# A change to a kernel

A Trainium2 kernel in raw Bass. Each change is traced through the code before it is run; then its result is given, and at the end why.

## The inputs

From the reference program:

~~~python
D_MODEL = 1024
BATCH = 1
SEQ = 256
DEPTH = 2
N_META = 16
D_MIX = D_MODEL
POOL_WIDTH = D_MIX // 4
POOL_WINDOWS = (2, 4, 8, 16)
POOL_GROUP = POOL_WIDTH // len(POOL_WINDOWS)
CONV_WIDTH = D_MIX // 4
CONV_K = 3
GLA_WIDTH = D_MIX // 2
GLA_HEADS = 4
GLA_DV = GLA_WIDTH // GLA_HEADS
GLA_DK = GLA_DV // 2
GLA_KW = GLA_HEADS * GLA_DK
GLA_GATE_RANK = 16
GLA_TAU = 16.0
GLA_CHUNK = 64
D_FF = 2816
FFN_RESID = 0.5
EPS = 1e-6
PROJ_SIZES = (POOL_WIDTH, CONV_WIDTH, CONV_WIDTH, CONV_WIDTH, GLA_KW, GLA_KW, GLA_WIDTH, GLA_GATE_RANK, GLA_WIDTH)
D_PROJ = sum(PROJ_SIZES)
kernel_name = 'hymba_pool_conv_gla_macaron_block'
_drawn_inputs = setup_inputs
def setup_inputs(seed: int = 0) -> dict:
    key = jax.random.key(seed)
    ks = jax.random.split(key, 22)
    f32 = jnp.float32
    nrm = lambda k, shape, s: jax.random.normal(k, shape, f32) * s
    gain = lambda k, shape: 1.0 + 0.02 * jax.random.normal(k, shape, f32)
    return {
        'x': nrm(ks[0], (BATCH, SEQ, D_MODEL), 1.0),
        'meta': nrm(ks[1], (N_META, D_MODEL), 1.0),
        'ffn1_pre': gain(ks[2], (DEPTH, D_MODEL)),
        'ffn1_post': gain(ks[3], (DEPTH, D_MODEL)),
        'ffn1_wg': nrm(ks[4], (DEPTH, D_MODEL, D_FF), D_MODEL ** -0.5),
        'ffn1_wu': nrm(ks[5], (DEPTH, D_MODEL, D_FF), D_MODEL ** -0.5),
        'ffn1_wd': nrm(ks[6], (DEPTH, D_FF, D_MODEL), D_FF ** -0.5),
        'mix_pre': gain(ks[7], (DEPTH, D_MODEL)),
        'mix_post': gain(ks[8], (DEPTH, D_MODEL)),
        'w_in': nrm(ks[9], (DEPTH, D_MODEL, D_PROJ), D_MODEL ** -0.5),
        'pool_w': nrm(ks[10], (DEPTH, len(POOL_WINDOWS), POOL_GROUP, POOL_GROUP), POOL_GROUP ** -0.5),
        'pool_scale': gain(ks[11], (DEPTH, POOL_WIDTH)),
        'conv_w': nrm(ks[12], (DEPTH, CONV_K, CONV_WIDTH), CONV_K ** -0.5),
        'gla_w2': nrm(ks[13], (DEPTH, GLA_GATE_RANK, GLA_KW), GLA_GATE_RANK ** -0.5),
        'gla_b2': nrm(ks[14], (DEPTH, GLA_KW), 0.01),
        'gla_norm': gain(ks[15], (DEPTH, GLA_WIDTH)),
        'w_out': nrm(ks[16], (DEPTH, D_MIX, D_MODEL), D_MIX ** -0.5),
        'ffn2_pre': gain(ks[17], (DEPTH, D_MODEL)),
        'ffn2_post': gain(ks[18], (DEPTH, D_MODEL)),
        'ffn2_wg': nrm(ks[19], (DEPTH, D_MODEL, D_FF), D_MODEL ** -0.5),
        'ffn2_wu': nrm(ks[20], (DEPTH, D_MODEL, D_FF), D_MODEL ** -0.5),
        'ffn2_wd': nrm(ks[21], (DEPTH, D_FF, D_MODEL), D_FF ** -0.5),
    }
def setup_inputs(seed=0):
    import zlib
    import numpy as np
    out = dict(_drawn_inputs(seed))
    spreads = {}
    factors = {'ffn1_post': 3.232,
     'mix_post': 2.691,
     'pool_scale': 12.181,
     'gla_b2': 8.0,
     'gla_norm': 13.593,
     'ffn2_pre': 4.072,
     'ffn2_post': 16.417}
    for name, (base, spread) in spreads.items():
        noise = np.random.default_rng([zlib.crc32(name.encode()), seed]).standard_normal(out[name].shape)
        drawn = base * np.exp(spread * noise) if base else spread * noise
        out[name] = __import__('jax').numpy.asarray(drawn.astype(out[name].dtype))
    for name, factor in factors.items():
        out[name] = (out[name] * factor).astype(out[name].dtype)
    return out
~~~

## The kernel

This version passes the check below. Parts that the changes do not touch are left out, as marked.

~~~python
from contextlib import ExitStack
import numpy as np
import concourse.bass as bass
from concourse import mybir
ALU = mybir.AluOpType
ACT = mybir.ActivationFunctionType
F32 = mybir.dt.float32
F32R = mybir.dt.float32r
I32 = mybir.dt.int32
U32 = mybir.dt.uint32
P = 128
NMETA = 16
# ... lines 13 to 17 left out
HEADS = 4
# ... lines 19 to 38 left out
def shape_constants(T):
# ... lines 40 to 42 left out
    for g, w in enumerate(POOL_WINDOWS):
        at = P + (g // 2) * T
        c[(g % 2) * 64:(g % 2) * 64 + 64, at:at + T] = 1.0 / np.minimum(t + 1, w)
    s, t = np.arange(P)[:, None] % 32, np.arange(32)[None, :]
    at = P + 2 * T
# ... lines 48 to 52 left out
def trunk(nc, x, meta, ffn1_pre, ffn1_post, ffn1_wg, ffn1_wu, ffn1_wd, mix_pre, mix_post, w_in,
# ... lines 54 to 56 left out
    T = SEQ + NMETA
    DEPTH = w_in.shape[0]
# ... lines 59 to 62 left out
    for layer in range(DEPTH):
        for kind in ("ffn1", "mix", "ffn2"):
            last = layer == DEPTH - 1
            phases.append(dict(
                kind=kind, layer=layer, u0=u0, b=len(phases),
# ... lines 68 to 72 left out
    NB = len(phases)
    def weights(ph):
        wg, wu, wd = (ffn1_wg, ffn1_wu, ffn1_wd) if ph["kind"] == "ffn1" else (ffn2_wg, ffn2_wu, ffn2_wd)
# ... lines 76 to 78 left out
    with ctx:
        def sb(name, shape, dt=F32):
            return ctx.enter_context(nc.sbuf_tensor(name, shape, dt))
        def sem(name):
            return ctx.enter_context(nc.semaphore(name))
# ... lines 84 to 94 left out
        w_glow = sb("w_glow", [P, DEPTH * KT, NMETA])
        ones = sb("ones", [P, T])
        par = sb("par", [P, P])
        r_pre = sb("r_pre", [P, T])
        eps = sb("eps", [P, 1])
        tables = sb("tables", [P, 32])
        w2 = sb("w2", [NMETA, DEPTH, 256])
# ... lines 102 to 107 stand in the diff
        stats = mean4[:, 0:24].rearrange("p (t n) -> p t n", t=2)
        moments, last_ms, last_rms, last_inv = (mean4[:, 24 + 4 * i:28 + 4 * i].rearrange("p (t n) -> p t n", t=2)
                                                for i in range(4))
        def mask(n, rows, cols):
            at = P + 2 * T + n * 32
            return cst[0:rows, at:at + cols].bitcast(U32)
        ffn_floats = 2 * FT * T + 8 * T
        PAD = 16
        mix_floats = (6 * 2 + 4 * 4 + 2 * HEADS + 4 + 2 + 8) * T + 1536 + 8 * 32 + 4 * TAIL + 2 * (2 + T) + 2 * T // BASE
# ... lines 117 to 139 left out
        la = place("la", [P, 2, T])
# ... lines 141 to 143 left out
        kd = place("kd", [P, 2, 2, T])
        v_tok = place("v_tok", [P, 3, 512])
        s_all = place("s_all", [P, 2, HEADS, T])
# ... lines 147 to 156 left out
        r_sq = g_out[:, 3, :]
        v_end = v_tok[:, 2, P:2 * P]
        inv_dec = lt
        c_b = lt
        y_head = v
        o_sq2 = kd
        f_flat = f[:, :, :].rearrange("p k t -> p (k t)")
        n_win = 2 * (PAD + T)
        pool_in, win_a, win_b = (f_flat[:, i * n_win:(i + 1) * n_win].rearrange("p (a t) -> p a t", a=2)
                                 for i in range(3))
        ps = ctx.enter_context(nc.psum_tensor("ps", [P, 8, 512], F32))
        raw_in = [sem(f"raw_in{i}") for i in range(RING)]
# ... lines 169 to 190 left out
        xh_ready = sem("xh_ready")
        xl_ready = sem("xl_ready")
        sq_ready = sem("sq_ready")
        ss_pre = sem("ss_pre")
        pre_root = sem("pre_root")
        pre_inv = sem("pre_inv")
        pre_bc = sem("pre_bc")
        r_pre_out = sem("r_pre_out")
        post_root = sem("post_root")
        post_inv = sem("post_inv")
        post_bc = sem("post_bc")
        eps_set = sem("eps_set")
        dve = sem("dve")
# ... lines 204 to 209 left out
        pair_out = sem("pair_out")
        sq_pair = sem("sq_pair")
        sq_used = sem("sq_used")
# ... lines 213 to 218 stand in the diff
        last_gain_in = sem("last_gain_in")
        tok_mm = sem("tok_mm")
        tok_ms = sem("tok_ms")
# ... lines 222 to 249 left out
        o_inv = sem("o_inv")
        og_done = sem("og_done")
        o_bc = sem("o_bc")
# ... lines 253 to 255 left out
        glow_out = sem("glow_out")
# ... lines 257 to 274 left out
        def load_rows(eng, name, src, per, landed):
# ... lines 276 to 280 left out
            eng.dma_start(par_rows[r0:r0 + DEPTH * per, :], by_tile).then_inc(landed, 16)
        def f32(ap):
            return ap.bitcast(F32)
        def quarters(x_, t0):
            return x_[:, t0:T].rearrange("p (j t) -> p j t", j=4)
# ... lines 286 to 289 left out
        def spread(ph_t0, n):
            w = (T - ph_t0) // 4
            src = ps[:, 4:8, 0:w]
            return src if n == 1 else src.unsqueeze(1).to_broadcast([P, n, 4, w])
# ... lines 294 to 398 left out
        def _(act):
# ... lines 400 to 409 left out
            def high(slot, n, arrived, free):
                act.wait_ge(raw_in[slot], arrived)
                act.wait_ge(unit_used, free)
                act.activation(w_hi[:, slot, 0:n], raw[:, slot, 0:n], ACT.Copy).then_inc(unit_hi, 1)
# ... lines 414 to 421 left out
            def pair_evac(blk, pair, bank, t0, sem_, count):
                src = ps[:, bank:bank + 2, 0:T - t0]
                mix = phases[blk]["kind"] == "mix"
                if pair < 3:
# ... lines 426 to 428 left out
                    act.activation(f[:, 2 * pair:2 * pair + 2, t0:T], src, ACT.Copy).then_inc(pair_out, 1)
# ... lines 430 to 437 left out
            def high_x(kk):
                act.wait_ge(h_ready, kk + 1)
                act.activation(x_hi[:, kk, :], h[:, kk, :], ACT.Copy, scale=col("ffn1_pre", 0, kk)).then_inc(xh_ready, 1)
            def first_high():
                tiles = lambda w: w[:, 0].rearrange("p (s n) -> p s n", s=2)[:, :, 512:1024]
                act.wait_ge(raw_in[0], 32)
                act.activation(tiles(w_hi), tiles(raw), ACT.Copy).then_inc(unit_hi, 1)
            def first_part(s_, arrived):
                act.wait_ge(arrived, 16)
                act.activation(w_hi[:, 0, 1024 * s_:1024 * s_ + 512], raw[:, 0, 1024 * s_:1024 * s_ + 512], ACT.Copy)\
# ... lines 448 to 464 left out
            for ph in phases:
                u0, layer, bnd, t0 = ph["u0"], ph["layer"], ph["b"], ph["t_in"]
                if bnd:
                    split_h(bnd, {"ffn1": "ffn1_pre", "mix": "mix_pre", "ffn2": "ffn2_pre"}[ph["kind"]], layer, t0)
                w4 = (T - t0) // 4
                act.wait_ge(ss_pre, bnd + 1)
                act.activation(mean4[:, 0:w4], ps[:, 4, 0:w4], ACT.Sqrt, bias=eps[:, :],
# ... lines 472 to 479 stand in the diff
                    fi = ph["f"]
                    def group(parity, ua, i4, i32, idx, dst, first=False):
                        high(ua % RING, UNIT, i32 + 32 * (ua // RING + 1), i4 + (ua + 1))
# ... lines 483 to 489 left out
                        act.activation(dst, up[:, parity, :, t0:T], ACT.Copy).then_inc(hid_hi_ready, 1)
# ... lines 491 to 496 left out
                    if bnd == NB - 1:
# ... lines 498 to 516 left out
                else:
                    m, t1 = ph["m"], ph["t_out"]
# ... lines 519 to 528 left out
                    def scores_out(j):
                        act.wait_ge(job_mm, JOBS * m + j + 1)
                        bank = job_bank(j)
                        if j < JOBS - 2:
                            bs = 2 * BASE << (j - 1)
                            hf = bs // 2
                            for o in range(0, P, bs):
                                src = ps[o:o + hf, bank:bank + 2, 0:4 * hf].rearrange("p r (g t) -> p r g t", g=4)
                                dst = s_all[o:o + hf, :, :, o + hf:o + bs].rearrange("p c (a r) t -> p r (c a) t", r=2)
                                last = act.activation(dst, src, ACT.Copy)
                        elif j == JOBS - 2:
                            last = act.activation(
                                s_all[:, 0, :, P:2 * P].rearrange("p (a r) t -> p r a t", r=2),
                                ps[:, bank:bank + 2, 0:2 * P].rearrange("p r (a t) -> p r a t", a=2), ACT.Copy)
                        else:
                            for c, at in ((0, 2 * P), (1, P)):
                                src = ps[:, bank:bank + 2, 2 * TAIL * c:2 * TAIL * (c + 1)]
                                last = act.activation(
                                    s_all[:, c, :, at:at + TAIL].rearrange("p (a r) t -> p r a t", r=2),
                                    src.rearrange("p r (a t) -> p r a t", a=2), ACT.Copy)
                        last.then_inc(act_out, 1)
                    act.wait_ge(r_pre_out, bnd + 1)
                    act.activation(r_sq, r_pre[:, :], ACT.Square).then_inc(r2_out, 1)
                    act.preload_act_table_set("natural_log_exp_and_others")
                    act.wait_ge(z_out, m + 1)
                    act.activation(lt[:, :, :], la[:, :, :], ACT.Abs).then_inc(lt_step, 1)
                    act.wait_ge(lt_step, 3 * m + 1)
                    act.activation(lt[:, :, :], lt[:, :, :], ACT.Exp, scale=-1.0).then_inc(lt_step, 1)
# ... lines 557 to 561 left out
                    act.activation(v[:, 0:2, :], ps[:, 6:8, 0:T], ACT.Copy)
                    act.activation(v_end[:, 0:64].rearrange("p (h t) -> p h t", h=2), ps[:, 6:8, T - 32:T],
                                   ACT.Copy).then_inc(v_out, 1)
# ... lines 565 to 568 left out
                    act.activation(v[:, 2:4, :], ps[:, 0:2, 0:T], ACT.Copy)
                    act.activation(v_end[:, 64:128].rearrange("p (h t) -> p h t", h=2), ps[:, 0:2, T - 32:T],
                                   ACT.Copy).then_inc(v_out, 1)
# ... lines 572 to 574 left out
                    for ch in range(2):
                        act.activation(v_tok[:, ch, :], ps[:, ch, :], ACT.Copy)
                    act.activation(v_tok[:, 2, 0:P], ps[:, 6, 0:P], ACT.Copy).then_inc(vt_out, 1)
# ... lines 578 to 586 left out
                    for o in range(0, P, 32):
                        last = act.activation(s_all[o:o + 32, :, :, o:o + 32].rearrange("p c (a r) t -> p r (c a) t", r=2),
                                              s_c[o:o + 32], ACT.Copy)
# ... lines 590 to 593 left out
                    def high_y(dst, src, **kw):
                        act.activation(dst, src, ACT.Copy, **kw).then_inc(y_hi, 1)
                    act.wait_ge(pool_mm, m + 1)
                    for a in range(2):
                        high_y(yq_hi[:, a, t1:T], ps[:, 2 + a, t1:T], scale=col("pool_scale", layer, a))
# ... lines 599 to 602 left out
                    for a in range(2):
                        act.wait_ge(y_ready, 6 * m + a + 1)
                        high_y(yq_hi[:, 2 + a, t1:T], c_cu[:, a, t1:T])
                    for p_ in range(2):
                        act.wait_ge(o_mm, 2 * m + p_ + 1)
                        act.activation(o_sq2[:, p_, :, t1:T], ps[:, 4 + 2 * p_:6 + 2 * p_, t1:T], ACT.Square)\
                           .then_inc(o_sq, 1)
                    act.wait_ge(o_sum, m + 1)
                    act.activation(la[:, 0, t1:T], ps[:, 3, t1:T], ACT.Sqrt, bias=eps[:, :], scale=1.0 / P)\
                       .then_inc(o_root, 1)
                    load_table(ACT.Silu)
                    for n in range(2):
                        act.wait_ge(m_evac, EVACS * m + OUT[("g0", "g1")[n]])
                        act.activation(g_out[:, 2 * n:2 * n + 2, t1:T], g_out[:, 2 * n:2 * n + 2, t1:T], ACT.Silu)\
                           .then_inc(g_silu, 1)
                        if n == 0:
                            ahead(12)
                    for a in range(4):
                        act.wait_ge(y_ready, 6 * m + a + 3)
                        high_y(x_hi[:, 4 + a, t1:T], y_head[:, a, t1:T])
                    ahead(13)
                    ahead(14)
                    load_table(ACT.Sqrt)
                    ahead(15)
                    for pair in range(2):
                        pair_evac(bnd, pair, 2 * pair, t1, unit_used, last_of(ph, 11))
                    ahead(16)
                    pair_evac(bnd, 2, 4, t1, half_done, m + 1)
                    pair_evac(bnd, 3, 6, t1, unit_used, last_of(ph, 13))
                t_end = ph["t_out"] if ph["kind"] == "mix" else t0
                act.wait_ge(ss_post, bnd + 1)
                w4 = (T - t_end) // 4
                act.activation(mean4[:, 0:w4], ps[:, 3, 0:w4], ACT.Sqrt, bias=eps[:, :],
                               scale=1.0 / D).then_inc(post_root, 1)
        @block.vector
        def _(v_):
# ... lines 639 to 649 left out
            def tok(r, a, t0):
                return r[:, t0:T].unsqueeze(1).to_broadcast([P, a, T - t0])
            def new_h(bnd, post, pre, layer, layer_pre, t0):
                def low_x(kk):
                    v_.wait_ge(xh_ready, 8 * bnd + kk + 1)
                    v_.scalar_tensor_tensor(x_lo[:, kk, t0:T], h[:, kk, t0:T], col(pre, layer_pre, kk),
                                            f32(x_hi[:, kk, t0:T]), ALU.mult, ALU.subtract).then_inc(xl_ready, 1)
# ... lines 657 to 662 left out
                def add(kk):
                    v_.wait_ge(dve, c[kk])
                    v_.scalar_tensor_tensor(h[:, kk, t0:T], f[:, kk, t0:T], col(post, layer, kk),
                                            h[:, kk, t0:T], ALU.mult, ALU.add).then_inc(h_ready, 1)
# ... lines 667 to 676 left out
                if phases[bnd]["kind"] == "mix":
                    v_.wait_ge(pre_inv, bnd + 1)
                    v_.wait_ge(glow_mm, phases[bnd]["m"] + 1)
                    w4 = T // 4
# ... lines 681 to 684 left out
                    last.then_inc(glow_out, 1)
                for kk in range(6, KT):
                    low_x(kk)
            def invert(root, count, done, t0):
                w4 = (T - t0) // 4
                v_.wait_ge(root, count)
                v_.reciprocal(root4[:, 0:w4], mean4[:, 0:w4]).then_inc(done, 1)
            def last_rows(u0):
# ... lines 693 to 708 left out
                for tt in range(2):
# ... lines 710 to 714 left out
                    v_.scalar_tensor_tensor(last_ms[:, tt, 0:1], moments[:, tt, 0:1], moments[:, tt, 0:1],
                                            moments[:, tt, 1:2], ALU.mult, ALU.add).then_inc(tok_ms, 1)
# ... lines 717 to 736 left out
            v_.memset(ones[:, :], 1.0).then_inc(ones_set, 1)
# ... lines 738 to 755 left out
            def low_x(kk):
                v_.wait_ge(xh_ready, kk + 1)
                v_.scalar_tensor_tensor(x_lo[:, kk, :], h[:, kk, :], col("ffn1_pre", 0, kk),
                                        f32(x_hi[:, kk, :]), ALU.mult, ALU.subtract).then_inc(xl_ready, 1)
# ... lines 760 to 777 left out
            invert(pre_root, 1, pre_inv, 0)
            POST = {"ffn1": "ffn1_post", "mix": "mix_post", "ffn2": "ffn2_post"}
            PRE = {"ffn1": "ffn1_pre", "mix": "mix_pre", "ffn2": "ffn2_pre"}
            for ph in phases:
                u0, layer, bnd, t0 = ph["u0"], ph["layer"], ph["b"], ph["t_in"]
                low_unit(u0 + 3, UNIT)
                if ph["kind"] != "mix":
                    fi = ph["f"]
                    def group(parity, ua, i4, idx, first=False):
                        low(ua % RING, UNIT, i4 + (ua + 1))
                        if first:
                            v_.wait_ge(r_pre_out, bnd + 1)
                        v_.wait_ge(unit_used, i4 + (ua + 2))
                        v_.wait_ge(hid_lo_ready, idx)
                        bank = 4 * parity
                        v_.tensor_tensor(gate[:, parity, :, t0:T], ps[:, bank:bank + 2, 0:T - t0],
                                         tok(r_pre, 2, t0), ALU.mult).then_inc(gate_ready, 1)
                        v_.tensor_tensor(up[:, parity, :, t0:T], ps[:, bank + 2:bank + 4, 0:T - t0],
                                         tok(r_pre, 2, t0), ALU.mult).then_inc(up_evac, 1)
# ... lines 797 to 802 left out
                    if bnd == NB - 1:
                        last_rows(u0)
                        continue
                    for pair in range(KT // 2):
                        last_pair = pair == KT // 2 - 1
                        for j in range(4):
# ... lines 809 to 811 left out
                            elif j < 3 and bnd < NB - 1:
                                low_unit(u, UNIT)
                        if bnd == 0 and pair == 1:
                            other_parameters()
                            v_.wait_ge(glow_in, 16 * DEPTH)
                            c0 = C["mix_pre"][0]
                            v_.tensor_tensor(w_glow[:, :, :], w_glow[:, :, :],
                                             par[:, c0:c0 + DEPTH * KT].unsqueeze(2).to_broadcast([P, DEPTH * KT, NMETA]),
                                             ALU.mult).then_inc(glow_ready, 1)
                    t_end = t0
                else:
                    m, t_end = ph["m"], ph["t_out"]
                    t1, tz = t_end, proj_from(ph, "cc")
# ... lines 825 to 862 left out
                    def k_decay(j):
# ... lines 864 to 868 left out
                        v_.tensor_tensor(keys(kd[:, j % 2]), keys(k), keys(d), ALU.mult).then_inc(k_dec, 1)
                    def take_scores(j):
# ... lines 871 to 875 left out
                        last = v_.copy_predicated(
                            s_c[:, :, :, :], mask(j, P, 32).unsqueeze(1).unsqueeze(1).to_broadcast([P, 2, 4, 32]), src)
                        if j < TAILED:
                            last = v_.copy_predicated(
                                s_last[:, :, :], mask(j, P, 32)[:, TAIL:32].unsqueeze(1).to_broadcast([P, 2, TAIL]),
                                ps[:, bank:bank + 2, P:P + TAIL])
                        last.then_inc(cp_out, 1)
                    def low_y(n, kk, src):
                        v_.wait_ge(y_hi, 8 * m + n)
                        hi, lo = (yq_hi, yq_lo) if kk < 4 else (x_hi, x_lo)
                        v_.tensor_tensor(lo[:, kk, t1:T], src, f32(hi[:, kk, t1:T]), ALU.subtract).then_inc(y_lo, 1)
                    def out_of_psum(name, dst, bank, used, by=r_pre):
                        ta = proj_from(ph, name)
                        v_.wait_ge(unit_used, last_of(ph, used))
                        v_.tensor_tensor(dst[:, :, ta:T], ps[:, bank:bank + 2, ta:T], tok(by, 2, ta), ALU.mult)\
                          .then_inc(m_evac, 1)
                    v_.wait_ge(z_mm, m + 1)
                    for a in range(2):
                        last = v_.tensor_scalar(la[:, a, :], ps[:, 4 + a, 0:T], col("gla_b2", layer, a),
                                                TAU * LOG_DECAY_MIN, ALU.add, ALU.max)
                    last.then_inc(z_out, 1)
                    v_.wait_ge(unit_used, last_of(ph, 1))
                    v_.scalar_tensor_tensor(q[:, :, t1:T], ps[:, 0:2, t1:T], 0.125, tok(r_pre, 2, t1), ALU.mult, ALU.mult)\
                      .then_inc(m_evac, 1)
                    v_.wait_ge(r2_out, m + 1)
                    out_of_psum("k", k[:, :, :], 2, 1, by=r_sq)
                    v_.wait_ge(lt_step, 3 * m + 3)
                    flat = lambda x_: x_[:, :, :].rearrange("p a t -> p (a t)")
                    c = mark(v_.scalar_tensor_tensor(flat(la), flat(la), 0.0, flat(lt), ALU.min, ALU.subtract))
                    v_.wait_ge(dve, c)
                    for a in range(2):
                        c = mark(v_.tensor_tensor_scan(b[:, a, :], ones[:, 0:T], la[:, a, :], 0.0, ALU.mult, ALU.add))
# ... lines 908 to 939 left out
                    for a in range(2):
                        v_.wait_ge(y_hi, 8 * m + a + 1)
                        v_.scalar_tensor_tensor(yq_lo[:, a, t1:T], ps[:, 2 + a, t1:T], col("pool_scale", layer, a),
                                                f32(yq_hi[:, a, t1:T]), ALU.mult, ALU.subtract).then_inc(y_lo, 1)
                    v_.wait_ge(m_evac, EVACS * m + OUT["cc"])
                    v_.wait_ge(unit_used, last_of(ph, 7))
                    v_.tensor_tensor(z_pad[:, :, 2 + tz:2 + T], ps[:, 0:2, tz:T], c_cu[:, :, tz:T], ALU.mult).then_inc(m_evac, 1)
                    v_.wait_ge(m_evac, EVACS * m + OUT["cu"])
                    for a in range(2):
                        c = mark(v_.tensor_scalar(c_cu[:, a, t1:T], z_pad[:, a, 2 + t1:2 + T], col("conv_w", layer, 4 + a),
                                                  None, ALU.mult))
                    for j in (1, 0):
                        for a in range(2):
                            v_.wait_ge(dve, c - 1)
                            c = mark(v_.scalar_tensor_tensor(c_cu[:, a, t1:T], z_pad[:, a, j + t1:j + T],
                                                             col("conv_w", layer, 2 * j + a), c_cu[:, a, t1:T],
                                                             ALU.mult, ALU.add))
                    for a in range(2):
                        v_.wait_ge(dve, c - 1 + a)
                        v_.tensor_tensor(c_cu[:, a, t1:T], c_cu[:, a, t1:T], c_b[:, a, t1:T], ALU.mult).then_inc(y_ready, 1)
                    ahead(10)
                    for a in range(2):
                        low_y(a + 3, 2 + a, c_cu[:, a, t1:T])
# ... lines 963 to 965 left out
                    v_.reciprocal(la[:, 1, t1:T], la[:, 0, t1:T]).then_inc(o_inv, 1)
                    def gated(a):
                        v_.wait_ge(g_silu, 2 * m + a // 2 + 1)
                        return v_.scalar_tensor_tensor(y_head[:, a, t1:T], ps[:, 4 + a, t1:T], col("gla_norm", layer, a),
                                                       g_out[:, a, t1:T], ALU.mult, ALU.mult)
                    gated(0)
                    gated(1)
                    out_of_psum("g1", g_out[:, 2:4, :], 0, 9)
                    gated(2)
                    gated(3).then_inc(og_done, 1)
                    v_.wait_ge(og_done, m + 1)
                    v_.wait_ge(o_bc, m + 1)
                    for a in range(4):
                        v_.tensor_tensor(y_head[:, a, t1:T], y_head[:, a, t1:T], ps[:, 4 + a, t1:T], ALU.mult)\
                          .then_inc(y_ready, 1)
                        if a > 0:
                            low_y(a + 4, 3 + a, y_head[:, a - 1, t1:T])
                    low_y(8, 7, y_head[:, 3, t1:T])
                    for j in range(12, 17):
                        ahead(j)
# ... lines 986 to 991 left out
                new_h(bnd + 1, POST[ph["kind"]], PRE[nx["kind"]], layer, nx["layer"], t_end)
        @block.gpsimd
        def _(pool):
# ... lines 995 to 1020 left out
            for ph in phases:
# ... lines 1022 to 1024 left out
                if ph["kind"] != "mix":
                    fi = ph["f"]
                    def group(parity, idx, dst_hi, dst_lo):
                        pool.wait_ge(silu_done, idx)
                        pool.wait_ge(up_evac, idx + 2)
                        pool.tensor_tensor(up[:, parity, :, t0:T], gate[:, parity, :, t0:T],
                                           up[:, parity, :, t0:T], ALU.mult).then_inc(hid_mul, 1)
# ... lines 1032 to 1101 left out
        def _(pe):
# ... lines 1103 to 1106 left out
            def unit(slot, count, view, k_list, m_list, bank, xs, t0, k_first, k_last, high=None, low=None,
                     m_sets=None, after=None, before_last=None, at=-1, between=None):
                pe.wait_ge(unit_lo, count)
                xh, xl = xs
                m_sets = m_sets or [m_list]
                def low_part(kk, kg, ms_):
                    pe.wait_ge(*low(kg))
# ... lines 1114 to 1117 left out
                for n, ms_ in enumerate(m_sets):
                    for kk, kg in enumerate(k_list):
# ... lines 1120 to 1122 left out
                        if high:
                            pe.wait_ge(*high(kg))
# ... lines 1125 to 1149 left out
            def add_tile(bank, src, t0, first, last):
                w4 = (T - t0) // 4
                for j in range(4):
                    ins = pe.matmul(ps[32 * j:32 * j + 32, bank, 0:w4], ones[:, 0:32],
                                    src[:, t0 + j * w4:t0 + (j + 1) * w4], start=first, stop=last)
                return ins
            def spread_roots(t0, done):
                w4 = (T - t0) // 4
                for j in range(4):
                    ins = pe.matmul(ps[:, 4 + j, 0:w4], ones[32 * j:32 * j + 1, 0:P], root4[32 * j:32 * j + 1, 0:w4],
                                    start=True, stop=True)
                ins.then_inc(done, 1)
            def sum_pairs(blk, t0):
                pe.wait_ge(sq_acc, blk + 1)
                if phases[blk]["kind"] == "mix":
                    pe.wait_ge(pair_out, 4 * blk + 2)
                add_tile(3, squares(blk, 0)[:, 0], t0, True, False)
                if phases[blk]["kind"] == "mix":
# ... lines 1168 to 1173 left out
                if n == 1:
                    last.then_inc(ss_post, 1)
            def opening(ph, view_of, t0):
                u0, bnd = ph["u0"], ph["b"]
                def first_token(mm):
                    return ph["t_out"] if ph["kind"] == "mix" and mm < 2 else t0
                def spread_pre():
                    pe.wait_ge(pre_inv, bnd + 1)
                    if ph["kind"] == "mix":
                        pe.wait_ge(glow_out, ph["m"] + 1)
                    spread_roots(t0, pre_bc)
                def decay_gate():
                    pe.wait_ge(r_pre_out, bnd + 1)
                    pe.wait_ge(mix_in, 48)
                    for a in range(2):
                        last = pe.matmul(ps[:, 4 + a, 0:T], w2[:, ph["layer"], a * P:(a + 1) * P], glow, start=True,
                                         stop=True)
                    last.then_inc(z_mm, 1)
                def with_low(j):
                    view = view_of((u0 + j) % RING)
                    for kk in range(4):
                        kg = 4 * j + kk
                        if ph["kind"] == "mix" and kg == 2 or bnd == 0 and kg == 7:
                            spread_pre()
                        if ph["kind"] == "mix" and kg == 5:
                            decay_gate()
                        pe.wait_ge(xl_ready, 8 * bnd + kg + 1)
                        for mm in range(4):
                            ta = first_token(mm)
                            last = pe.matmul(ps[:, mm, ta - t0:T - t0], view(w_hi, kk, mm), x_lo[:, kg, ta:T],
                                             start=False, stop=kg == KT - 1)
                    last.then_inc(unit_used, 1)
                def first_units():
                    def products(w, j, k_list):
                        view = view_of(j)
                        for kk in k_list:
                            kg = 4 * j + kk
                            pe.wait_ge(xh_ready, kg + 1)
                            for mm in range(4):
                                pe.matmul(ps[:, mm, 0:T], view(w, kk, mm), x_hi[:, kg, :],
                                          start=kg == 0 and w is w_hi, stop=False)
# ... lines 1215 to 1232 left out
                for j in range(2 if bnd else 0):
# ... lines 1234 to 1236 left out
                    for kk in range(4):
                        kg = 4 * j + kk
                        pe.wait_ge(xh_ready, 8 * bnd + kg + 1)
                        for mm in range(4):
                            ta = first_token(mm)
                            o = ps[:, mm, ta - t0:T - t0]
                            pe.matmul(o, view(w_hi, kk, mm), x_hi[:, kg, ta:T], start=kg == 0, stop=False)
                            pe.matmul(o, view(w_lo, kk, mm), x_hi[:, kg, ta:T], start=False, stop=False)
# ... lines 1245 to 1253 left out
                if ph["kind"] == "mix":
                    pe.wait_ge(glow_ready, 1)
                    w4 = T // 4
                    for kk in range(KT):
                        for j in range(4):
                            last = pe.matmul(ps[32 * j:32 * j + NMETA, 5, 0:w4], w_glow[:, ph["layer"] * KT + kk, :],
                                             h[:, kk, j * w4:(j + 1) * w4], start=kk == 0, stop=kk == KT - 1)
                    last.then_inc(glow_mm, 1)
                if bnd:
                    with_low(0)
                    if ph["kind"] != "mix":
                        spread_pre()
                    with_low(1)
                else:
                    with_low(1)
            def last_down(d0, hid_tile, ups):
                def products(half, j, tt):
# ... lines 1271 to 1276 left out
                    for kk in range(nk):
                        kg = k0 + kk
                        if half == 0 and tt == 0:
                            pe.wait_ge(*hid_tile(kg))
                        pe.matmul(o, hid_hi[:, kg, rows_], w(w_hi, kk), start=kg == 0, stop=False)
                        pe.matmul(o, hid_lo[:, kg, rows_], w(w_hi, kk), start=False, stop=False)
                        last = pe.matmul(o, hid_hi[:, kg, rows_], w(w_lo, kk), start=False, stop=kg == FT - 1)
# ... lines 1284 to 1330 left out
            for ph in phases:
                u0, layer, bnd, t0 = ph["u0"], ph["layer"], ph["b"], ph["t_in"]
                xs = (x_hi, x_lo)
                if ph["kind"] != "mix":
                    fi = ph["f"]
                    def group(parity, ja, i4, idx):
                        pe.wait_ge(up_evac, idx)
                        for j in range(2):
                            u = u0 + ja + j
                            unit(u % RING, i4 + (u + 1 + RING), up_view(u % RING), range(4 * j, 4 * j + 4), range(4),
                                 4 * parity, xs, t0, 0, KT - 1)
                    pe.wait_ge(up_evac, GROUPS * fi + 1)
                    opening(ph, up_view, t0)
                    pe.wait_ge(r_pre_out, bnd + 1)
                    with pe.Fori(0, GROUPS // 2) as i:
                        for g in (1, 2):
                            group(g % 2, 2 * g, i * 4, i * 2 + (GROUPS * fi + g + 1))
                    d0 = u0 + UP_UNITS
                    hid = (hid_hi, hid_lo)
                    pe.wait_ge(up_evac, GROUPS * fi + GROUPS + 1)
                    def hid_tile(kg):
                        return (hid_lo_ready, GROUPS * fi + kg // 2 + 1 + 2)
                    if bnd == NB - 1:
                        last_down(d0, hid_tile, GROUPS * fi + GROUPS + 2)
                        continue
                    for pair in range(KT // 2):
# ... lines 1357 to 1363 left out
                        for j, nk in enumerate(DOWN_K):
# ... lines 1365 to 1368 left out
                            if pair == 3 and j == 3:
                                kw = dict(m_sets=[[0], [1]], after=[tile_done])
# ... lines 1371 to 1377 left out
                else:
                    m, t1 = ph["m"], ph["t_out"]
# ... lines 1380 to 1393 left out
                    def wait_out(name):
                        pe.wait_ge(m_evac, EVACS * m + OUT[name])
# ... lines 1396 to 1465 left out
                    for a in range(2):
                        last = pe.matmul(ps[:, 2 + a, t1:T], wp[:, layer, a, :], y_tmp[:, a, t1:T], start=True, stop=True)
# ... lines 1468 to 1474 left out
                    for hh in range(HEADS):
                        vv = v_tok[:, :, hh * P:(hh + 1) * P]
                        o = ps[:, 4 + hh]
                        pe.matmul(o[:, t1:T], vv[:, 0], s_all[:, 0, hh, t1:T], start=True, stop=False)
                        pe.matmul(o[:, P:T], vv[:, 1], s_all[:, 1, hh, 0:P + TAIL], start=False, stop=False)
                        rows_ = slice(32 * hh, 32 * hh + 32)
                        last = pe.matmul(o[:, 2 * P:T], v_tok[rows_, 2, 0:P], s_last[rows_, hh % 2], start=False, stop=True)
                        if hh % 2:
                            last.then_inc(o_mm, 1)
                    wait_out("cu")
                    part("g1", 0, 0, 4)
                    wait_out("g0")
                    for hh in range(HEADS):
                        pe.wait_ge(o_sq, 2 * m + hh // 2 + 1)
                        last = pe.matmul(ps[32 * hh:32 * hh + 32, 3, t1:T], ones[:, 0:32], o_sq2[:, hh // 2, hh % 2, t1:T],
                                         start=True, stop=True)
                    last.then_inc(o_sum, 1)
                    part("g1", 0, 4, KT)
                    def out_unit(j, bank, **kw):
                        u = u0 + j
                        kh = 4 * (j % 2)
                        unit(u % RING, u + 1 + RING, k_view(u % RING, 4, 512), range(kh, kh + 4), range(4),
                             bank, xs if kh else (yq_hi, yq_lo), t1, 0, KT - 1, **kw)
                    def spread_o():
                        pe.wait_ge(o_inv, m + 1)
                        pe.wait_ge(og_done, m + 1)
                        for hh in range(HEADS):
                            last = pe.matmul(ps[:, 4 + hh, t1:T], ones[32 * hh:32 * hh + 1, 0:P],
                                             la[32 * hh:32 * hh + 1, 1, t1:T], start=True, stop=True)
                        last.then_inc(o_bc, 1)
                    pe.wait_ge(o_root, m + 1)
                    y_waits = dict(high=lambda kg: (y_hi, 8 * m + kg + 1), low=lambda kg: (y_lo, 8 * m + kg + 1))
                    out_unit(10, 0, m_sets=[[2, 3], [0, 1]], between=lambda: wait_out("g1"), before_last=spread_o, at=2,
                             **y_waits)
                    out_unit(11, 0, **y_waits)
                    out_unit(12, 4)
                    out_unit(13, 4, m_sets=[[0, 1], [2], [3]], after=[half_done, tile_done])
                    sum_pairs(bnd, t1)
                    sum_tile(bnd, t1, 0)
                    sum_tile(bnd, t1, 1)
                stay_warm(2, 1)
# ... lines 1516 to 1519 left out
                spread_roots(t_end, post_bc)
# ... lines 1521 to 1524 left out
def kernel(**inputs):
# ... lines 1526 to 1530 left out
    args = [nc.dram_tensor(n, a.shape, mybir.dt.from_np(a.dtype), kind="ExternalInput").ap()
            for n, a in arrays.items()]
    out = nc.dram_tensor("out", inputs["x"].shape, F32, kind="ExternalOutput").ap()
# ... lines 1534 to 1536 left out
~~~

## The check

Each version is built for the chip and then run in the instruction-level simulator with its race detector on. The run must end, and the outputs must be finite and agree with the reference within bounds. A version can fail by a data race, a semaphore race, a deadlock, NaN or inf, wrong values, a read of memory that it has not written, or a refusal by the build. The simulator fills memory that was never written with NaN and refuses most reads of bytes that still belong to an earlier tile.

## Change 1, to the kernel above

~~~diff
--- before.py
+++ after.py
@@ -102,6 +102,7 @@
         wp = sb("wp", [P, DEPTH, 2, P])
         ident = cst[:, 0:P]
         inv_count = cst[:, P:P + 2 * T].rearrange("p (a t) -> p a t", a=2)
+        r_mem = nc.dram_tensor("r_mem", [NB, 4, T // 4], F32, kind="Internal").ap()
         sq_odd = sb("sq_odd", [P, 2, T])
         mean4 = sb("mean4", [P, T // 4])
         root4 = sb("root4", [P, T // 4])
@@ -213,6 +214,7 @@
         sq_acc = sem("sq_acc")
         sq_step = sem("sq_step")
         sq_half = sem("sq_half")
+        r_stored = sem("r_stored")
         sq_sum = sem("sq_sum")
         ss_post = sem("ss_post")
         done_out = sem("done_out")
@@ -472,8 +474,11 @@
                                scale=1.0 / D).then_inc(pre_root, 1)
                 if bnd:
                     high_unit(u0 + 3, UNIT)
-                act.wait_ge(pre_bc, bnd + 1)
-                act.activation(quarters(r_pre, t0), spread(t0, 1), ACT.Copy).then_inc(r_pre_out, 1)
+                act.wait_ge(pre_inv, bnd + 1)
+                act.dma_start(r_mem[bnd, :, 0:w4], root4[0:P:32, 0:w4]).then_inc(r_stored, 16)
+                act.wait_ge(r_stored, 16 * (bnd + 1))
+                act.dma_start(quarters(r_pre, t0), r_mem[bnd:bnd + 1, :, 0:w4].to_broadcast([P, 4, w4]))\
+                   .then_inc(r_pre_out, 16)
                 if bnd == 0:
                     high_unit(3, UNIT)
                 if ph["kind"] != "mix":
~~~

### Trace

1. Hunks in order.
   - Hunk 1 adds DRAM `r_mem` [NB, 4, T // 4].
   - Hunk 2 adds semaphore `r_stored`.
   - Hunk 3 removes ACT's `pre_bc` wait and its copy from PSUM banks 4 to 7 into `r_pre`. It adds a wait on `pre_inv`, a DMA `root4` → `r_mem`, a wait on `r_stored`, and a broadcast DMA `r_mem` → `r_pre` that increments `r_pre_out` by 16 instead of 1.

2. Shapes. T = 256 + 16 = 272, so T // 4 = 68. DEPTH = 2 with three kinds gives NB = 6. `root4[0:P:32, 0:w4]` names partitions 0, 32, 64 and 96, which are the rows `spread_roots` reads as `root4[32 * j:32 * j + 1, 0:w4]`. With t0 = 0, w4 is 68. The store is 4 x 68 into `r_mem[bnd, :, 0:68]`. The load is [128, 4, 68] into `quarters(r_pre, 0)`, the same column order as `spread(t0, 1)`. Both ends are fp32 and the partition is dim 0. A repeated source is allowed for a DMA. Shapes and bounds close.

3. Is `root4` written before the store reads it? `v_.reciprocal(root4[:, 0:w4], mean4[:, 0:w4]).then_inc(done, 1)` increments `pre_inv` on completion, and ACT waits `pre_inv >= bnd + 1`. Block 0 waits for 1. The write is ordered ahead of the store.

4. Does the load read `r_mem` only after the store lands? The Trainium skill's DMA page says that sharing a queue does not order two DMAs; the full completion count does. `act.wait_ge(r_stored, 16 * (bnd + 1))` waits 16, 32, ..., 96, with one store in flight at a time. Each wait is exact. The later overwrite of `root4` for the post norm needs `post_root`, which ACT issues after this wait. This closes.

5. Does removing the `pre_bc` wait expose PSUM? PE still runs `spread_roots(t0, pre_bc)` into banks 4 to 7, now without a reader there. ACT's last printed read of bank 4 is the Sqrt that increments `pre_root`. `pre_inv` follows `pre_root`, and `spread_pre` waits on `pre_inv`, so that read is finished. The spread is wasted work, and the printed lines show no conflict from it.

6. Who waits on `r_pre_out`? The printed waits are `act.wait_ge(r_pre_out, bnd + 1)` before the Square, `v_.wait_ge(r_pre_out, bnd + 1)` in `group`, and `pe.wait_ge(r_pre_out, bnd + 1)` in `decay_gate` and in the ffn block. None of them is in the diff. The counts after the new DMAs are 16, 32, ..., 96, while the waits ask for 1, 2, ..., 6.

7. Block 0, ffn1. The wait is 1 and the DMA adds 16. The DMA page says an intermediate value does not tell which bytes have landed, so on the chip VectorE could multiply by a partly written `r_pre`. If an increment of 16 arrived in one piece, this block alone would be ordered. The fault does not rest on that choice, as block 1 shows.

8. Block 1, mix, layer 0. The semaphore already stands at 16 from block 0. ACT issues the second load into `r_pre`, then reaches `act.wait_ge(r_pre_out, 2)`. That wait passes at once, and `act.activation(r_sq, r_pre[:, :], ACT.Square)` reads `r_pre` while the DMA writes it. Could ACT's queue order protect it? The issuing engine only starts the DMA, and the data is ordered by its completion semaphore, which would be 32 here. No printed wait on ACT before the Square asks for 32.

9. Could VectorE be ordered some other way in block 1? `q` is taken from PSUM times `tok(r_pre, 2, t1)` after `unit_used` reaches `last_of(ph, 1)`. That unit includes `decay_gate`, whose wait is `r_pre_out >= 2`, already true. `k` waits on `r2_out`, which comes from the unprotected Square. Neither chain contains the second DMA's completion, so `q`'s read of `r_pre` races too, while `k` reads `r_sq`, which the Square made from its unprotected read.

10. Middle and last blocks. Block 2 waits for 3 with at least 16 present. Block 5 waits for 6 with up to 80 present before its own load. In every block after the first, `r_pre` is read with nothing behind the load. The reads may see the previous block's scales, giving finite wrong values, but the unordered write and read come first.

11. Deadlock? Every `r_pre_out` wait is below the counts reached, and `pre_inv` depends on `pre_root`, issued earlier on ACT. No printed cycle is added. Is it a semaphore race instead? The loads are issued one block apart, and block 0's increment always satisfies block 1's threshold. What is missing is order between the DMA's bytes and their readers, although the partial count in block 0 is also unsound.

12. Forecast: the store and reload are well formed and ordered through `r_stored`. The consumers keep thresholds of `bnd + 1` against increments of 16. The certain failure is the write of `r_pre` by the second DMA, unordered with ACT's Square and VectorE's multiplies in block 1. A data race should be reported before any comparison of values. A semaphore report is the less likely alternative.

Verdict before the run: it fails with a data race (chance of passing: 3 in 100).

### Result

The version failed with a semaphore race.

~~~text
SemaphoreRace: PE (I-3310) waits for semaphore $137 r_pre_out >= 1, which can be met part-way through Activation (I-680) (incremented it to 16): on hardware the wait may pass before all of it has landed.
~~~

## Trying a fix

Steps 6 and 7 found this: PE (I-3310) is the waiter for `r_pre_out >= 1`, and Activation (I-680) is the reload that takes it to 16. Completion must be awaited in full; relaying it through ACT as one increment also serves any `r_pre_out` wait among the left-out lines.

~~~diff
--- before.py
+++ after.py
@@ -477,7 +477,9 @@
                 act.wait_ge(pre_inv, bnd + 1)
                 act.dma_start(r_mem[bnd, :, 0:w4], root4[0:P:32, 0:w4]).then_inc(r_stored, 16)
-                act.wait_ge(r_stored, 16 * (bnd + 1))
+                act.wait_ge(r_stored, 16 * (2 * bnd + 1))
                 act.dma_start(quarters(r_pre, t0), r_mem[bnd:bnd + 1, :, 0:w4].to_broadcast([P, 4, w4]))\
-                   .then_inc(r_pre_out, 16)
+                   .then_inc(r_stored, 16)
+                act.wait_ge(r_stored, 16 * (2 * bnd + 2))
+                act.activation(quarters(r_pre, t0), quarters(r_pre, t0), ACT.Copy).then_inc(r_pre_out, 1)
                 if bnd == 0:
                     high_unit(3, UNIT)
~~~

`r_stored` now counts store and reload, 32 per block, and ACT waits for each DMA before starting the next, so the six blocks end at 192 with no partial count. The in-place Copy keeps the values and restores `r_pre_out` to one per block, matching every `bnd + 1` wait. The remaining risk is a left-out reader or PSUM hazard that the dropped `pre_bc` wait used to order; the printed chains through `pre_inv` and `ss_pre` make that unlikely. Chance of passing: 85 in 100.

The patched version failed with a data race.

~~~text
PsumBankConflict: PSUM bank conflict (core 0): PE WRITE(ps) and the earlier PE WRITE(ps) both use PSUM bank 5, partitions 0-31, and nothing orders them: the earlier instruction is PE instruction #1793 and engine PE is only synchronized with PE instructions through #1783. PSUM collision: two Tensor Engine matmuls from different row tiles (stationary operands at SBUF partitions 32 and 0, tiling mode 32x128) write the same PSUM bank quadrant (partitions 0-127 and 0-127) without ordering. The PE array runs different row tiles of one tiling mode concurrently; on trn2 this is NRT error 1004 (PSUM_COLLISION) at 4 or more fp32 columns per matmul and silently wrong sums at 1-2 columns. Order the two with a semaphore wait, or put them on different banks. (neuron-cc's scheduler fences such pairs, in a pass concourse does not run; Tile serializes the accesses to each PSUM bank.)
[cut]
~~~

### A second try, on top of the first

The first fault is gone; another that it hid now shows. In bank 5 the printed pair that fits is `spread_roots` at j = 1, whose stationary row is `ones[32:33]`, and `decay_gate` at a = 1, whose `w2` starts at partition 0. Both write 128 partitions. PE #1793 is the earlier write, and PE is synchronized only through #1783; the message is cut after that. Queue order does not separate row tiles of one tiling mode. The original chain did: the spread incremented `pre_bc`, ACT waited for it before incrementing `r_pre_out`, and `decay_gate` waited for `r_pre_out`. Change 1 removed ACT's `pre_bc` wait, and the first patch left it out. The repair must put the spread's completion behind `r_pre_out` again. Doing so on ACT covers the ffn groups too, whereas a PE wait in `decay_gate` covers one place.

~~~diff
--- before.py
+++ after.py
@@ -481,4 +481,5 @@
                    .then_inc(r_stored, 16)
                 act.wait_ge(r_stored, 16 * (2 * bnd + 2))
+                act.wait_ge(pre_bc, bnd + 1)
                 act.activation(quarters(r_pre, t0), quarters(r_pre, t0), ACT.Copy).then_inc(r_pre_out, 1)
                 if bnd == 0:
~~~

`r_pre_out` again follows both the complete reload and the finished spread, so `decay_gate` starts its bank 5 write after the row tile 32 write has landed, in both mix blocks. `pre_bc` rises by one per block, so the count is exact. The spread needs `pre_inv` and, in a mix block, `glow_out`, as in the original, so no cycle is added. What remains is a left-out reader of `r_pre` that the reload overtakes before `pre_bc`. Chance of passing: 91 in 100.

The patched version passed the check.

The pass confirms that the relayed count and ACT's `pre_bc` wait close both reported faults. The first try ran the relay without the `pre_bc` wait and met the second fault; the `pre_bc` wait without the relay was not tried, and the patched version was not run on a chip. Both orders are real, so the faults are cured. Given up are the DMA's own `r_pre_out` increment and independence from the unread spread. "The repair must" is too strong: a `pre_bc` wait in `decay_gate` would also order the reported pair.

## Why change 1 failed

The rule is in the Trainium skill's DMA page: each participating engine posts its own +1, and only the full 16 means that all data landed. Before the change, ACT's copy raised `r_pre_out` by one on completion, so a threshold of `bnd + 1` could not be met part-way.

A chip could be harmed, though likely not through the named wait: the still present `spread_pre` had already made PE wait for `pre_inv`, and PE does not read `r_pre`. VectorE's `v_.wait_ge(r_pre_out, bnd + 1)` has the same threshold, and behind it `tok(r_pre, 2, t0)` can read bytes that have not landed (not run).

The second fault rests on the skill's PSUM page: two TensorE writes from different row tiles of one tiling mode must not meet in one bank and quadrant. On trn2 that gives error 1004 or silently wrong sums where the two run concurrently. ACT's copy was the detour that made PE wait for its own spread.

The trace in hindsight. Step 7 reached the faulty arithmetic in block 0 and then set it aside: "If an increment of 16 arrived in one piece, this block alone would be ordered." The DMA page it had just cited says the increment does not arrive in one piece. That step also traced VectorE's wait alone and left out PE's `pe.wait_ge(r_pre_out, bnd + 1)`.

Step 11 asked whether this was a semaphore race and called the partial count merely "also unsound". A wait for 1 against a first increment of 16 is that class by itself, and it comes ahead of the block 1 reads on which step 12 rested. Step 12 therefore ranked the later symptom first.

The block 1 data race in steps 8 and 9 follows from the same thresholds. No run shows it; the patched version removes it, because ACT waits for the whole reload before it raises `r_pre_out`.

Step 5 looked for readers of banks 4 to 7 and found "no conflict". It did not compare the spread with PE's next writes there. The run after the first try found one in bank 5.

To carry over. When a compute instruction's increment of 1 becomes a DMA's 16, list every wait on that semaphore on all engines and compare the first one with 16. A wait that can be met part-way through that first increment, with nothing else that orders it after the DMA's completion, is a semaphore race already in the first round, before any stale read of a later round. When a wait is removed, look also for what it ordered through other engines, including two TensorE writes from different row tiles to one bank.
